# A change to a kernel

A Trainium2 kernel in Tile. Each change is traced through the code before it is run; then its result is given, and at the end why.

## The inputs

From the reference program:

~~~python
D_MODEL = 1024
BATCH = 1
SEQ = 512
DEPTH = 1
CHUNK = 64
N_META = 16
META_PAD = CHUNK - N_META
Q_BLOCK = 128
FOX_HEADS = 8
FOX_HEAD_DIM = 64
FOX_WIDTH = FOX_HEADS * FOX_HEAD_DIM
GDN_HEADS = 8
GDN_HEAD_DIM = 64
GDN_WIDTH = GDN_HEADS * GDN_HEAD_DIM
GDN_CONV = 4
D_FF = 2816
FFN_CONV = 3
IN_SPLITS = (3 * FOX_WIDTH, FOX_HEADS, 3 * GDN_WIDTH, GDN_WIDTH, GDN_HEADS, GDN_HEADS, 2 * D_MODEL)
IN_WIDTH = 3 * FOX_WIDTH + FOX_HEADS + 4 * GDN_WIDTH + 2 * GDN_HEADS + 2 * D_MODEL
RMS_EPS = 1e-6
NEG_INF = -1e30
kernel_name = "hybrid_fox_gdn_convffn_meta"
_first_inputs = setup_inputs
_narrow_inputs = setup_inputs
~~~

The reference program's inputs, by name, type and shape:

~~~text
x: float32 [1, 512, 1024]
meta_tokens: float32 [16, 1024]
w_in: float32 [1, 1024, 5656]
fgt_bias: float32 [1, 8]
gdn_conv_w: float32 [1, 4, 1536]
gdn_a_log: float32 [1, 8]
gdn_dt_bias: float32 [1, 8]
gdn_norm_w: float32 [1, 64]
gate_bias: float32 [1, 2048]
w_branch_fox: float32 [1, 512, 1024]
w_branch_gdn: float32 [1, 512, 1024]
w_out: float32 [1, 1024, 1024]
norm_mix_w: float32 [1, 1024]
norm_ffn_w: float32 [1, 1024]
ffn_w_up: float32 [1, 1024, 5632]
ffn_conv_w: float32 [1, 3, 5632]
ffn_conv_b: float32 [1, 5632]
ffn_w_down: float32 [1, 2816, 1024]
norm_final_w: float32 [1024]
~~~

## The kernel

This version passes the check below. Parts that the changes do not touch are left out, as marked.

~~~python
import math
from contextlib import ExitStack, nullcontext
import numpy as np
import concourse.bass as bass
import concourse.tile as tile
from concourse import mybir
from concourse._compat import with_exitstack
from concourse.bass_isa import ReduceOp
from concourse.masks import make_identity
F32 = mybir.dt.float32
F32R = mybir.dt.float32r
I32 = mybir.dt.int32
# ... lines 13 to 17 left out
P = 128
D = 1024
KT = D // P
T = 528
NM = 16
OFF = 14
TO = T - OFF
# ... lines 25 to 27 left out
NCH = 9
C = 64
TP = NCH * C
EPS = 1e-6
GATES = list(range(8, 16)) + list(range(8))
TMPB = {'y': 2, 'cv': 2, 'th': 1, 'sq': 1}
SZB = 2
SOLVEP = 300
BF_A = 3
BFM = (0, 1, 3)
BPARTS = 1
INORDER = ()
W0K = 2
CC_AT = 1
N_WARM = 8
LAG = 0
X_AHEAD = 1
XPRIO = 1000
CSTQ = 1
# ... lines 47 to 53 stand in the diff
SOON_W = 200
SOON_E = 200
SOON_B = 100
F2B = 4
# ... lines 58 to 78 stand in the diff
        if dbg is not None:
            dbg(nc, name, ap)
    keep = ctx.enter_context(tc.tile_pool(name="keep", bufs=1))
    wraw = ctx.enter_context(tc.tile_pool(name="wraw", bufs=3))
    whi = ctx.enter_context(tc.tile_pool(name="whi", bufs=2))
    wlo = ctx.enter_context(tc.tile_pool(name="wlo", bufs=2))
    dram = ctx.enter_context(tc.tile_pool(name="dram", bufs=1, space=DRAM))
    mmp = ctx.enter_context(tc.tile_pool(name="mmp", bufs=3, space=PSUM))
    cst = keep.tile([P, C_N], F32, name="cst")
    prm = keep.tile([P, PG_N], F32, name="prm")
    ident = keep.tile([P, P], F32, name="ident")
    ones = keep.tile([P, P], F32, name="ones")
    epsb = keep.tile([P, 2], F32, name="epsb")
    dve.memset(ones, 1.0)
    dve.memset(epsb[:, 0:1], EPS)
    dve.memset(epsb[:, 1:2], 64.0 * EPS)
    make_identity(nc, ident)
    warm = mmp.tile([P, 512], F32, tag="mm", name="ps_warm")
    for i in range(N_WARM):
        pe.matmul(warm[:, 0:P], ident, ident, start=True, stop=True)
    def weights(src, k, name, eng=None, parts=1, cut=True):
        n = k * P
        raw = wraw.tile([P, 8 * P], F32, tag="raw", name=f"raw_{name}")
        hi = whi.tile([P, 8 * P], F32R, tag="hi", name=f"hi_{name}")
        lo = wlo.tile([P, 8 * P], F32R, tag="lo", name=f"lo_{name}")
        step = n // parts
# ... lines 105 to 107 left out
        with tc.high_priority(offset=SOON_W):
            for a in range(0, n, step):
                act.activation(hi[:, a:a + step], raw[:, a:a + step], AF.Copy)
                (eng or dve).tensor_tensor(lo[:, a:a + step], raw[:, a:a + step], hi[:, a:a + step].bitcast(F32), op=ALU.subtract)
        return hi, lo
    def product(ps, wh, wl, xh, xl, k0, k, a, b, first=True, last=True, w0=0):
        for i in range(k):
            ws = slice((w0 + i) * P, (w0 + i + 1) * P)
            pe.matmul(ps, wh[:, ws], xh[:, k0 + i, a:b], start=first and i == 0, stop=False)
            pe.matmul(ps, wh[:, ws], xl[:, k0 + i, a:b], start=False, stop=False)
            pe.matmul(ps, wl[:, ws], xh[:, k0 + i, a:b], start=False, stop=last and i == k - 1)
# ... lines 119 to 123 left out
    def norm_scale(pl, y, parts, n):
        v = pl.tile([P, n], F32, tag="nv", bufs=1, name="nv")
        t = pl.tile([P, n], F32, tag="nt", bufs=1, name="nt")
        for ps, a, b in parts:
            act.activation(y[:, a:b], ps, AF.Ln, scale=1.0 / D, bias=epsb[:, 0:1])
            dve.tensor_scalar(v[:, a:b], ps, 1.0 / D, EPS, op0=ALU.mult, op1=ALU.add)
        act.activation(y, y, AF.Exp, scale=-0.5)
        dve.tensor_tensor(t, y, y, op=ALU.mult)
        dve.scalar_tensor_tensor(t, t, -0.5, v, op0=ALU.mult, op1=ALU.mult)
        dve.scalar_tensor_tensor(y, t, 1.5, y, op0=ALU.add, op1=ALU.mult)
    ld = dram.tile([NCH, 4, P, C], F32, name="ld")
# ... lines 135 to 140 left out
    qd = dram.tile([12, P, T], F32, name="qd")
# ... lines 142 to 145 left out
    def bank(tag, name):
        return gps.tile([P, 512], F32, tag=tag, name=name, bufs=2 if tag == "a" else 3)
# ... lines 148 to 150 left out
    xh = projp.tile([P, KT, T], F32R, name="xh")
    xl = projp.tile([P, KT, T], F32R, name="xl")
    rstd = projp.tile([P, T], F32, name="rstd")
    rstdh = projp.tile([P, T], F32, name="rstdh")
    HALF = ((0, 264), (264, T))
    HALFO = ((OFF, OFF + 258), (OFF + 258, T))
    early = [(0, p) for p in range(4)] + [(1, g) for g in GATES[:N_EARLY]]
    early[X_AT:X_AT] = [(2, j) for j in range(3, 3 + N_FOX)]
    order, rest = list(range(9)), [(13, 17, 33)[kind] + i for kind, i in early]
    for step in PLAN.split():
# ... lines 161 to 166 left out
    for p in range(4):
        order += [33 + j for j in range(max(3 * p, 3 + N_FOX), 3 * p + 3)]
        order += [late_gates.pop(0) for _ in range(min(LATE[p], len(late_gates)))]
    order += late_gates
    ready, begun = {}, {}
    def w_in_tile(i):
        ready[i] = weights(w_in[i].rearrange("p k c -> p (k c)"), KT, f"in{i}", dve)
    def begin(i, halves, banks="mm"):
# ... lines 175 to 179 left out
        for h, (a, b) in enumerate(halves):
            tag = banks if isinstance(banks, str) else banks[h]
            ps = mmp.tile([P, 512], F32, tag="mm", name=f"ps_in{i}") if tag == "mm" else bank(tag, f"ps_in{i}")
# ... lines 183 to 194 left out
    with tc.tile_pool(name="inp", bufs=1) as inp:
        xr = inp.tile([P, KT, T], F32, name="xr")
        nc.scalar.dma_start(prm, par)
        w01, raw01 = [], []
        for i in range(2):
            raw01.append(wraw.tile([P, 8 * P], F32, tag="raw", name=f"raw_in{i}"))
            w01.append((inp.tile([P, 8 * P], F32R, name="hi_in0"), inp.tile([P, 8 * P], F32R, name="lo_in0")) if i == 0 else
                       (whi.tile([P, 8 * P], F32R, tag="hi", name="hi_in1"), wlo.tile([P, 8 * P], F32R, tag="lo", name="lo_in1")))
# ... lines 203 to 212 left out
        for k in range(KT):
            g = prm[:, PG_MIX + k:PG_MIX + k + 1]
            with tc.high_priority(offset=XPRIO):
                act.activation(xh[:, k, :], xr[:, k, :], AF.Copy, scale=g)
                if k in w01_at:
                    for i in range(2):
                        hi, lo = w01[i]
                        act.activation(hi[:, w01_at[k]], raw01[i][:, w01_at[k]], AF.Copy)
                dve.scalar_tensor_tensor(xl[:, k, :], xr[:, k, :], g, xh[:, k, :].bitcast(F32), op0=ALU.mult, op1=ALU.subtract)
                if k in w01_at:
                    for i in range(2):
                        hi, lo = w01[i]
# ... lines 225 to 240 left out
        parts = []
# ... lines 242 to 267 left out
        act.activation(gt, gt, AF.Tanh, bias=gbh[:, i:i + 1])
# ... lines 269 to 289 left out
    def fox_tiles(pl, pairs):
# ... lines 291 to 293 left out
        for h2 in range(2):
# ... lines 295 to 297 left out
        pool.tensor_copy(vh[:, :, 1, :], ones[:, 0:1].unsqueeze(2).broadcast_to([P, 5, C]))
# ... lines 299 to 304 left out
    def fox_q(p):
# ... lines 306 to 314 left out
        for h2 in range(2):
            r, q = slice(h2 * C, (h2 + 1) * C), slice((1 - h2) * C, (2 - h2) * C)
            act.activation(QH[r, h2, :], qf[r, 2:TO], AF.Copy)
            act.activation(QH[q, h2, :], qf[r, 2:TO], AF.Copy)
            dve.tensor_tensor(QL[r, h2, :], qf[r, 2:TO], QH[r, h2, :].bitcast(F32), op=ALU.subtract)
    def fox_k(p):
# ... lines 321 to 324 left out
        if 0 < p and 3 * p + 1 < 3 + N_FOX:
            nc.sync.dma_start(kf[:, 0:T], qd[3 * p + 1, :, 0:T])
# ... lines 327 to 329 left out
        for h2 in range(2):
            r, q = slice(h2 * C, (h2 + 1) * C), slice((1 - h2) * C, (2 - h2) * C)
            act.activation(KS[r, h2, 0:T], kf[r], AF.Copy)
            dve.tensor_tensor(KS[q, h2, 0:T], kf[r], KS[r, h2, 0:T].bitcast(F32), op=ALU.subtract)
    def fox_v(p):
        vf = fox.tmp(f"vf{p}")
        VH, VL = fox.vh[p], fox.vl[p]
        def evac(ps, a, b):
            dve.tensor_tensor(vf[:, a:b], ps, rstd[:, a:b], op=ALU.mult)
        if 0 < p and 3 * p + 2 < 3 + N_FOX:
            nc.sync.dma_start(vf[:, 0:T], qd[3 * p + 2, :, 0:T])
        else:
            project(35 + 3 * p, HALF, evac)
        pv = fox.bank("ps_fv")
        pw = fox.bank("ps_fw")
        for j in range(4):
            pe.transpose(pv[:, j * P:(j + 1) * P], vf[:, j * P:(j + 1) * P], ident)
        pe.transpose(pw[0:NM, 0:P], vf[:, SEQ:T], ident)
        act.activation(fox.vt[p], pv[0:NM, 0:P], AF.Copy)
        for ps, js, n in ((pv, slice(0, 4), P), (pw, slice(4, 5), NM)):
            src = ps[0:n, 0:(js.stop - js.start) * P].rearrange("p (j a c) -> p j a c", a=2, c=C)
            hi, lo = VH[0:n, js, 0:3:2, :], VL[0:n, js, 0:3:2, :]
            act.activation(hi, src, AF.Copy)
            dve.tensor_tensor(lo, src, hi.bitcast(F32), op=ALU.subtract)
    def fox_scores(p, h2):
# ... lines 355 to 357 left out
        for j, (c0, n, m0, dw, so, po) in enumerate(KTL):
            np_ = P if j < 4 else NM
            ps = fox.bank("ps_s")
            ks = slice(j * P, j * P + np_)
            pe.matmul(ps[0:np_, m0:], ks_[:, h2, ks], qh[:, h2, m0:], start=True, stop=False)
            pe.matmul(ps[0:np_, m0:], ks_[:, h2, ks], ql[:, h2, m0:], start=False, stop=True)
            nb = negc[0:np_, j, h:h + 1]
            mask = cst[0:np_, C_M0:C_M0 + dw] if j == 0 else cst[0:np_, C_M1:C_M1 + dw]
            dve.scalar_tensor_tensor(s[0:np_, so:so + dw], ps[0:np_, c0:c0 + dw], nb, mask,
                                     op0=ALU.add, op1=ALU.add)
            if n > dw:
                act.activation(s[0:np_, so + dw:so + n], ps[0:np_, c0 + dw:], AF.Identity, bias=nb)
            if j == 1:
                if MXC:
                    act.activation(mx[:, 0:c0], s[:, 0:c0], AF.Copy)
# ... lines 373 to 379 left out
        for j, (c0, n, m0, dw, so, po) in enumerate(KTL):
            np_ = P if j < 4 else NM
            dve.tensor_tensor(s[0:np_, so:so + n], s[0:np_, so:so + n], mb[0:np_, c0:], op=ALU.subtract)
        act.activation(s[:, 0:1328], s[:, 0:1328], AF.Exp, scale=0.5)
        act.activation(s[0:NM, 1328:], s[0:NM, 1328:], AF.Exp, scale=0.5)
        return s
    def fox_values(p, h2, s, den):
        VH, VL, PH, PL = fox.vh[p], fox.vl[p], PHb[h2], PLb[h2]
        r, q = slice(h2 * C, (h2 + 1) * C), slice((1 - h2) * C, (2 - h2) * C)
        for np_, a, b, po in ((P, 0, 1184, 0), (P, 1184, 1328, 1296), (NM, 1328, NS, 1440)):
            hi, lo = PH[0:np_, po:po + b - a], PL[0:np_, po:po + b - a]
            act.activation(hi, s[0:np_, a:b], AF.Copy)
            dve.tensor_tensor(lo, s[0:np_, a:b], hi.bitcast(F32), op=ALU.subtract)
        o = fps.tile([P, 512], F32, tag="o", bufs=2, name="ps_fo")
        vs = slice(h2, h2 + 2)
        for j, (c0, n, m0, dw, so, po) in enumerate(KTL):
            pr = slice(po - (c0 - m0), po + n)
            for t, (v, w) in enumerate(((VH, PH), (VH, PL), (VL, PH))):
                pe.matmul(o[:, m0:], v[:, j, vs, :].rearrange("p a c -> p (a c)"), w[:, pr],
                          start=j == 0 and t == 0, stop=j == 4 and t == 2)
        n = 1 if p < 3 else C
        act.activation(den[r.start:r.start + n], o[q.start:q.start + n], AF.Copy)
        act.activation(ofT[r, p, 2:], o[r], AF.Copy)
    with ExitStack() as gctx:
        gp = gctx.enter_context(tc.tile_pool(name="gp", bufs=1))
        subp = proj_ctx.enter_context(tc.tile_pool(name="sp", bufs=1, side="right"))
        ep_ctx = ExitStack()
        ep = ep_ctx.enter_context(tc.tile_pool(name="ep", bufs=1, side="right"))
        def tmp(tag, name):
            return ep.tile([P, T], F32, tag=tag, name=name, bufs=TMPB[tag])
        def main(ap):
            return ap.rearrange("p (n c) -> p n c", c=C)
        hmE = ep.tile([104, P], F32R, name="hmE")
        pool.memset(hmE.bitcast(F32), 0.0)
        dve.tensor_copy(hmE[0:40].rearrange("p (a b) -> p a b", b=C),
# ... lines 415 to 423 stand in the diff
        R1, R2, KB, AB = [], [], [], ep.tile([104, 2, TP], F32R, name="AB")
        def chunk_constants():
            for i in range(2):
                r1 = ep.tile([104, 4, 2, C], F32R, name=f"r1_{i}")
                pool.tensor_tensor(r1, cst[0:104, C_R1:C_R1 + 128].rearrange("p (b c) -> p b c", b=2).unsqueeze(1).broadcast_to([104, 4, 2, C]),
                                   cst[0:104, C_PM:C_PM + 4].unsqueeze(2).unsqueeze(3).broadcast_to([104, 4, 2, C]), op=ALU.mult)
                R1.append(r1)
                r2 = ep.tile([104, 2, C], F32R, name=f"r2_{i}")
                pool.tensor_tensor(r2, cst[0:104, C_R2:C_R2 + C].unsqueeze(1).broadcast_to([104, 2, C]),
                                   cst[0:104, C_HM2:C_HM2 + 2].unsqueeze(2).broadcast_to([104, 2, C]), op=ALU.mult)
                R2.append(r2)
                kb = ep.tile([P, 4, P], F32, name=f"kb_{i}")
# ... lines 436 to 442 stand in the diff
        def evac_small(ps, a, b):
            t = VB.rearrange("p a b c -> p (a b c)")[:, 512 + a:512 + b]
            dve.tensor_tensor(t[0:72, :b - a], ps[0:72, :], rstd[0:72, a:b], op=ALU.mult)
            sc, bi = cst[0:72, C_SG:C_SG + 1], sbs
            if a == 0:
                act.activation(xs[:, 0:NM], t[0:72, 0:NM], AF.Identity, scale=sc, bias=bi)
                act.activation(xs[:, P:P + 248], t[0:72, NM:264], AF.Identity, scale=sc, bias=bi)
            else:
                act.activation(xs[:, P + 248:], t[0:72, :264], AF.Identity, scale=sc, bias=bi)
        project(0, HALF, evac_small)
        W = 5 * 24
        ps = bank("a", "ps_t")
        for j in range(5):
            pe.transpose(ps[:, j * 72:(j + 1) * 72], xs[:, j * P:(j + 1) * P], ident[0:72, 0:72])
        sx, sp, se, s2, sr = (og[:, 640 + i * W:640 + (i + 1) * W] for i in range(5))
        sx, sp = (t.rearrange("p (a b) -> p a b", b=24) for t in (sx, sp))
        for g in range(3):
            dve.tensor_copy(sx[:, :, g * 8:(g + 1) * 8],
                            ps[:, 0:360].rearrange("p (j g) -> p j g", g=72)[:, :, g * 32:g * 32 + 8])
        sxf = sx.rearrange("p a b -> p (a b)")
        act.activation(se, sxf, AF.Abs)
        act.activation(se, se, AF.Exp, scale=-1.0)
        dve.tensor_scalar(s2, se, 2.0, None, op0=ALU.add)
        dve.reciprocal(s2, s2)
        dve.tensor_tensor(se, se, s2, op=ALU.mult)
        dve.tensor_tensor(s2, se, se, op=ALU.mult)
        dve.tensor_scalar(sr, s2, 1.0 / 17, None, op0=ALU.mult)
        for m in (15, 13, 11, 9, 7, 5, 3):
            dve.scalar_tensor_tensor(sr, sr, 1.0 / m, s2, op0=ALU.add, op1=ALU.mult)
        dve.tensor_scalar(s2, se, 2.0, None, op0=ALU.mult)
# ... lines 473 to 506 stand in the diff
        CUT = NM + 256
        def gdn_tile(kind, pair, ss=None):
            idx = kind * 4 + pair
            y = tmp("y", f"y{idx}")
            def evac(ps, a, b):
                dve.tensor_tensor(y[:, a:b], ps, rstdh[:, a:b], op=ALU.mult)
            project(1 + idx, HALF, evac)
            cw = prm[:, PG_GC + 4 * idx:PG_GC + 4 * idx + 4]
            a = tmp("cv", f"cv{idx}")
            act.activation(a, y[:, 0:T], AF.Copy, scale=cw[:, 3:4])
            for j in range(1, 4):
                dve.scalar_tensor_tensor(a[:, j:], y[:, 0:T - j], cw[:, 3 - j:4 - j], a[:, j:],
                                         op0=ALU.mult, op1=ALU.add)
            th = tmp("th", f"th{idx}")
            act.activation(th, a, AF.Tanh)
            if kind == 2:
                dve.scalar_tensor_tensor(a, th, 1.0, a, op0=ALU.add, op1=ALU.mult)
                return a
            d0, d1 = kq[:, pair, kind, 0, 0:NM], kq[:, pair, kind, 1:, :]
            dve.scalar_tensor_tensor(d0, th[:, 0:NM], 1.0, a[:, 0:NM], op0=ALU.add, op1=ALU.mult)
            dve.scalar_tensor_tensor(d1, main(th[:, NM:]), 1.0, main(a[:, NM:]), op0=ALU.add, op1=ALU.mult)
            sq = tmp("sq", f"sq{idx}")
            sqh, sql = (subp.tile([P, 1024], F32R, tag=t, name=n)[:, 0:T] for t, n in (("LS", f"sqh{idx}"), ("X", f"sql{idx}")))
            for t in (sqh, sq):
                act.activation(t[:, 0:NM], d0, AF.Square)
                act.activation(main(t[:, NM:T]), d1, AF.Square)
            dve.tensor_tensor(sql, sq, sqh.bitcast(F32), op=ALU.subtract)
            sel = selR[:, pair * 8:pair * 8 + 8]
            for i, t in enumerate((sqh, sql)):
                first, last = pair == 0 and i == 0, pair == 3 and i == 1
                pe.matmul(ss[0][0:8, 0:CUT], sel, t[:, 0:CUT], start=first, stop=last)
# ... lines 538 to 544 stand in the diff
                    t0 = NM + i * P if w == P else 0
                    pe.transpose(pv[0:w, i * P:(i + 1) * P], v[:, t0:t0 + w], ident)
                for i in range(2 if w == P else 1):
                    ns, r, w2 = slice(1 + i, NCH, 2) if w == P else slice(0, 1), slice(i * C, i * C + min(w, C)), min(w, C)
# ... lines 549 to 596 stand in the diff
            r1, r2, kb = R1[n % 2], R2[n % 2], KB[n % 2]
            for p in range(4):
                act.activation(r1[0:40, p], AB[0:40, :, cols].bitcast(F32), AF.Copy, scale=cst[0:40, C_PM + p:C_PM + p + 1])
            for h2 in range(2):
                act.activation(r2[64:104, h2], AB[64:104, 0, cols].bitcast(F32), AF.Copy, scale=cst[64:104, C_HM2 + h2:C_HM2 + h2 + 1])
            for h2 in range(2):
                rows = slice(h2 * C, (h2 + 1) * C)
                act.activation(kb[rows, :, rows], kq[rows, :, 0, n, :], AF.Copy)
            r1f = r1.rearrange("p a b c -> p (a b c)")
            pd = bank("a", "ps_d")
            pe.matmul(pd, r2.rearrange("p a b -> p (a b)"), r1f, start=True, stop=True)
            dx = ep.tile([P, 512], F32, tag="dx", bufs=2, name="dx")
            act.activation(dx, pd, AF.Exp)
            pa = bank("b", "ps_e")
            pe.matmul(pa, hmE, r1f, start=True, stop=True)
            ex = ep.tile([P, 512], F32, tag="ex", bufs=2, name="ex")
            act.activation(ex, pa, AF.Exp)
            pk = bank("b", "ps_kk")
            for p in range(4):
                pe.matmul(pk[:, p * P:(p + 1) * P], kb[:, p, :], kq[:, p, :, n, :],
                          start=True, stop=True)
            dve.tensor_tensor(LA[:, n].rearrange("p a b c -> p (a b c)"), pk, dx, op=ALU.mult)
            if n % 2 == 0 and n < NCH - 1:
                pt = bank("a", "ps_kt")
                for p in range(4):
                    pe.transpose(pt[:, p * P:(p + 1) * P], kq[:, p, 0, n:n + 2, :].rearrange("p a b -> p (a b)"), ident)
# ... lines 623 to 630 stand in the diff
            dve.tensor_tensor(kqn, kqn, ex.rearrange("p (a b c) -> p a b c", a=4, b=2), op=ALU.mult)
        LA2 = LA.rearrange("p n q w c -> p (n q) w c")
        def solve(L, Y, m, sub):
            np_ = L.shape[0]
            pool.memset(Y, 0.0)
            pool.memset(Y.rearrange("p a b -> p (a b)")[:, 0::m + 1], 1.0)
            for j in range(m - 1):
                w = m - 1 - j
                t = sub()[0:np_, 0:(j + 1) * w].rearrange("p (a b) -> p a b", b=w)
                dve.tensor_tensor(t, L[:, j, j + 1:].unsqueeze(1).broadcast_to([np_, j + 1, w]),
                                  Y[:, 0:j + 1, j:j + 1].broadcast_to([np_, j + 1, w]), op=ALU.mult)
                dve.tensor_tensor(Y[:, 0:j + 1, j + 1:], Y[:, 0:j + 1, j + 1:], t, op=ALU.subtract)
        def solve_meta():
            L0, X0 = (subp.tile([P, 1024], F32, tag=t, name=n)[0:8, 0:256].rearrange("p (a b) -> p a b", b=16)
                      for t, n in (("LS", "L0"), ("X", "X0")))
# ... lines 646 to 649 left out
            for h2 in range(2):
                nc.sync.dma_start(LA[h2 * C:h2 * C + 16, 0, :, 0, 0:16],
                                  x0d[h2 * 4:h2 * 4 + 4].rearrange("m s c -> s m c"))
        TZ = gp.tile([P, 32, 32], F32, name="TZ")
        def solve_blocks(_):
            LS, X = (subp.tile([P, 1024], F32, tag=n, name=n).rearrange("p (a b) -> p a b", b=32) for n in ("LS", "X"))
# ... lines 656 to 658 left out
            with tc.high_priority(offset=SOLVEP):
                solve(LS, X, 32, lambda: subp.tile([P, 256], F32, tag="sub", name="sub"))
                act.activation(LS[0:C], X[0:C].rearrange("p s c -> p c s"), AF.Copy)
            nc.sync.dma_start(td, LS[0:C])
            nc.sync.dma_start(xd, X)
# ... lines 664 to 669 left out
        def join_blocks(g):
            ms = range(g * 16, g * 16 + 16)
            pz = bank("a", "ps_z3")
# ... lines 673 to 676 left out
            for r in range(0, P, C):
                act.activation(TZ[r + 32:r + C, ms.start:ms.stop], pz[r + 32:r + C].rearrange("p (a b) -> p a b", b=32),
                               AF.Copy, scale=-1.0)
            pz = bank("a", "ps_z4")
# ... lines 681 to 684 left out
            for r in range(0, P, C):
                act.activation(LA2[r:r + 32, 4 + ms.start:4 + ms.stop, 0, 32:],
                               pz[r:r + 32].rearrange("p (a b) -> p a b", b=32), AF.Copy)
        S = gp.tile([P, 4, C], F32, name="S")
        ssn_, rsn_, rsv_ = (gp.tile([P, 3, 3, 4], F32, name=n) for n in ("ssn", "rsn", "rsv"))
        rst_ = gp.tile([P, 3, 3, 4], F32, name="rst")
        ON = []
        def heads(ps, o, lhsT, rhs, pairs, start=True, stop=True):
            for p in pairs:
                for h2 in range(2):
                    rows = slice(h2 * C, (h2 + 1) * C)
                    pe.matmul(ps[rows, o + p * C:o + (p + 1) * C], lhsT(rows, p), rhs[rows, p, :],
                              start=start is True or start == p, stop=stop, skip_group_check=start is not True)
        def chunk_step(n):
            p1, p2 = bank("b", "ps_1"), bank("b", "ps_2")
            kt = KTn[n] if n < NCH - 1 else None
            vn = gp.tile([P, 4, C], F32, tag="vn", bufs=2, name="vn")
            scd = r = None
            if n:
                r = gp.tile([P, 4, C], F32, tag="r", bufs=2, name="r")
                if n < NCH - 1:
                    scd = gp.tile([P, 4, C], F32, tag="scd", bufs=2, name="scd")
                    dve.tensor_tensor(scd, S, cd[:, :, n:n + 1].broadcast_to([P, 4, C]), op=ALU.mult)
            with tc.high_priority(offset=URGENT):
                for g in range(0, 4, GRP):
                    pairs, ps, pc = range(g, g + GRP), slice(g, g + GRP), slice(g * C, (g + GRP) * C)
                    if n:
                        heads(p1, 0, lambda rows, p: kq[rows, p, 0, n, :], S, pairs)
                        dve.tensor_tensor(r[:, ps], VB[:, n, ps], p1[:, pc].rearrange("p (a b) -> p a b", b=C), op=ALU.subtract)
                    heads(p1, 256, lambda rows, p: LA[rows, n, p, 0, :], r if n else VB[:, 0], pairs)
                    if n:
                        heads(p2, 0, lambda rows, p: kq[rows, p, 1, n, :], S, pairs, start=0, stop=False)
                    act.activation(vn[:, ps].rearrange("p a b -> p (a b)"), p1[:, 256 + g * C:256 + (g + GRP) * C], AF.Copy)
                    if n < NCH - 1:
                        heads(p1, 0, lambda rows, p: kt[rows, p, :], vn, pairs)
                        src = p1[:, pc].rearrange("p (a b) -> p a b", b=C)
                        if n:
                            dve.tensor_tensor(S[:, ps], scd[:, ps], src, op=ALU.add)
                        else:
                            dve.tensor_copy(S[:, ps], src)
            heads(p2, 0, lambda rows, p: LA[rows, n, p, 1, :], vn, range(4), start=None if n else 0)
            o = gp.tile([P, 256], F32, tag="o", bufs=4, name="o")
            act.activation(o, p2[:, 0:256], AF.Copy)
            sq = gp.tile([P, 256], F32, tag="osq", name="osq")
            act.activation(sq, o, AF.Square)
            dve.tensor_reduce(ssn_[:, n // 3, n % 3, :], sq.rearrange("p (a b) -> p a b", b=C), axis=AX.X, op=ALU.add)
            ON.append(o)
        def chunk_norm(i):
            ssn, rsn, rsv, t = (t[:, i] for t in (ssn_, rsn_, rsv_, rst_))
            dve.tensor_scalar(rsv, ssn, 1.0 / C, EPS, op0=ALU.mult, op1=ALU.add)
            dve.tensor_scalar(t.bitcast(I32), rsv.bitcast(I32), 1, None, op0=ALU.logical_shift_right)
            dve.tensor_scalar(rsn.bitcast(I32), t.bitcast(I32), -1.0, float(0x5f3759df), op0=ALU.mult, op1=ALU.add)
            for _ in range(3):
                dve.tensor_tensor(t, rsn, rsn, op=ALU.mult)
                dve.scalar_tensor_tensor(t, t, -0.5, rsv, op0=ALU.mult, op1=ALU.mult)
                dve.scalar_tensor_tensor(rsn, t, 1.5, rsn, op0=ALU.add, op1=ALU.mult)
        def chunk_out(n):
            o = ON[n]
            o3 = o.rearrange("p (a b) -> p a b", b=C)
            dve.tensor_tensor(o3, o3, rsn_[:, n // 3, n % 3, :].unsqueeze(2).broadcast_to([P, 4, C]), op=ALU.mult)
            po = bank("a", "ps_o")
            for j in range(2):
                pe.transpose(po[:, j * P:(j + 1) * P], o[:, j * P:(j + 1) * P], ident)
            lo, w, first = (0, 2, OFF) if n == 0 else (2 + (n - 1) * C, C, 0)
            sz = gp.tile([P, 4, C], F32, tag="sz", bufs=SZB, name="sz")[:, :, 0:w]
            nc.sync.dma_start(sz, zd[:, :, lo:lo + w].rearrange("q p c -> p q c"))
            dve.scalar_tensor_tensor(ogT[:, :, lo:lo + w],
                                     po[:, 0:256].rearrange("p (a b) -> p a b", b=C)[:, :, first:first + w],
                                     prm[:, PG_NW:PG_NW + 1], sz, op0=ALU.mult, op1=ALU.mult)
# ... lines 754 to 793 left out
    with ExitStack() as fctx:
# ... lines 795 to 797 left out
        fps = fps_ctx.enter_context(tc.tile_pool(name="fps", bufs=1, space=PSUM, reuse_waits="tile"))
# ... lines 799 to 810 left out
        fox.pool, fox.bufs = fp, 2
        fox.tmp = lambda name: (fox.fx.tile([P, T], F32, tag="tmp", bufs=2, name=name) if name in FXT
                                else f2.tile([P, T], F32, tag="tmp", name=name))
        fox.bank = lambda name: fps.tile([P, 512], F32, tag="s", bufs=3, name=name)
# ... lines 815 to 818 left out
        for h2 in range(2):
# ... lines 820 to 896 left out
        dve.tensor_tensor(lo, src, hi.bitcast(F32), op=ALU.subtract)
# ... lines 898 to 912 left out
    for e in range(KT):
        wh, wl, w0 = branch_weights(w_bg, "bg", e)
# ... lines 915 to 924 left out
    h2 = late.tile([P, KT, TO], F32, name="h2")
# ... lines 926 to 928 left out
    with ExitStack() as bctx:
# ... lines 930 to 950 left out
        for e in range(KT):
            wh, wl, w0, pss = begun_bf.pop(e, None) or (*branch_weights(w_bf, "bf", e), None)
# ... lines 953 to 986 left out
        parts = []
        for a, b in HO:
            ps = mmp.tile([P, 512], F32, tag="mm", name="ps_n2")[:, :b - a]
            pe.matmul(ps, ones, acc[:, a:b], start=True, stop=True)
            parts.append((ps, a, b))
        with tc.high_priority():
            norm_scale(bp, rstd2, parts, TO)
        note("h2", h2.rearrange("p a b -> p (a b)"))
    rb_ctx.close()
    mix_ctx.close()
    with ExitStack() as uctx:
# ... lines 998 to 1003 left out
        def up_tile(i):
            wh, wl = weights(w_up[i].rearrange("p k c -> p (k c)"), KT, f"up{i}")
# ... lines 1006 to 1010 left out
            w = prm[:, PG_FC + 3 * i:PG_FC + 3 * i + 3]
            o = utmp(f"v{i}")[:, 0:SEQ]
            act.activation(o, y[:, 2:], AF.Identity, scale=w[:, 2:3], bias=prm[:, PG_FB + i:PG_FB + i + 1])
            dve.scalar_tensor_tensor(o, y[:, 1:TO - 1], w[:, 1:2], o, op0=ALU.mult, op1=ALU.add)
            dve.scalar_tensor_tensor(o, y[:, 0:SEQ], w[:, 0:1], o, op0=ALU.mult, op1=ALU.add)
            return o
        for f in range(FT):
# ... lines 1018 to 1022 left out
            if f == 0:
                note("act0", g)
        acc = ap.tile([P, SEQ], F32, name="acc3")
        rstd3 = ap.tile([P, SEQ], F32, name="rstd3")
        def down_weights(e, c):
            k0, kn = ((0, 8), (8, 8), (16, 6))[c]
            return k0, kn, weights(w_down[e, :, k0:k0 + kn].rearrange("p k c -> p (k c)"), kn, f"dn{e}_{c}")
        def residual(e, ps, a, b):
            h3 = h2[:, e, 2 + a:2 + b]
            dve.tensor_tensor(h3, h3, ps, op=ALU.add)
            if e == 0:
                act.activation(acc[:, a:b], h3, AF.Square)
            else:
                sq = utmp("sq3")[:, 0:b - a]
                act.activation(sq, h3, AF.Square)
                if e < KT - 1 or a == 0:
                    pool.tensor_tensor(acc[:, a:b], acc[:, a:b], sq, op=ALU.add)
            act.activation(h3, h3, AF.Copy, scale=prm[:, PG_FIN + e:PG_FIN + e + 1])
            return sq if e else None
        ln_exp_table()
        for e in range(KT - 1):
            ps = mmp.tile([P, 512], F32, tag="mm", name="ps_dn")
            for c in range(3):
                k0, kn, (wh, wl) = down_weights(e, c)
                product(ps, wh, wl, fh, fl, k0, kn, 0, SEQ, first=c == 0, last=c == 2)
            residual(e, ps, 0, SEQ)
        dw = {}
        def last_half(a, b, parts):
            for c, i, n in parts:
                if c not in dw or (a and c == 0):
                    dw[c] = down_weights(KT - 1, c)
                k0, kn, (wh, wl) = dw[c]
                first, last = (c, i) == (2 if a else 0, 0), (c, i + n) == ((0, 8) if a else (2, 6))
                product(ps[a], wh, wl, fh, fl, k0 + i, n, a, b, first=first, last=last, w0=i)
        def scaled(i, a, b):
            h3 = h2[:, 2 * i:2 * i + 2, 2 + a:2 + b]
            dve.tensor_tensor(h3, h3, rstd3[:, a:b].unsqueeze(1).broadcast_to([P, 2, b - a]), op=ALU.mult)
            (nc.sync if i % 2 else nc.scalar).dma_start(out[:, 2 * i:2 * i + 2, a:b], h3)
        ps = {a: mmp.tile([P, 512], F32, tag="mm", name="ps_dn")[:, 0:256] for a in (0, 256)}
# ... lines 1062 to 1065 left out
        with tc.high_priority():
            residual(KT - 1, ps[0], 0, 256)
            with behind(pe):
                pe.matmul(pn[0], ones, acc[:, 0:256], start=True, stop=True)
# ... lines 1070 to 1073 left out
        pe.matmul(pn[256], ones, acc[:, 256:SEQ], start=True, stop=False)
        last_half(256, SEQ, TAIL2)
        with tc.high_priority():
            sq = residual(KT - 1, ps[256], 256, SEQ)
            pe.matmul(pn[256], ones, sq, start=False, stop=True)
# ... lines 1079 to 1085 left out
def _tiles(w):
    k, n = w.shape
    return np.ascontiguousarray(w.reshape(k // P, P, n // P, P).transpose(2, 1, 0, 3))
def _twos(t):
    n, p, k, m = t.shape
    return np.ascontiguousarray(t.reshape(n // 2, 2, p, k, m).transpose(0, 2, 1, 3, 4).reshape(n // 2, p, 2 * k, m))
def _cols(v):
    return v.reshape(-1, P).T
def _constants():
    r = np.arange(P)
    live = (r % 32) < 8
    hm = (live[:, None] & ((r % 2)[:, None] == np.arange(2))).astype(np.float32)
    pm = (live[:, None] & (((r % 8) // 2)[:, None] == np.arange(4))).astype(np.float32)
    sg = np.where(r < 64, -1.0, 1.0).astype(np.float32)[:, None]
    sel = (np.arange(8)[None, None, :] == 2 * np.arange(4)[None, :, None] + (r // C)[:, None, None])
    s, c = (r % C)[:, None], np.arange(C)[None, :]
    rows = np.concatenate([np.arange(8, 32), np.arange(40, 64), np.arange(72, 88)])
    mask = np.zeros((P, 2, C))
    mask[rows] = np.stack([np.where(s[:C] < c, 0.0, NEG), np.where(s[:C] <= c, 0.0, NEG)], 1)
    pick = np.zeros((P, C))
    pick[rows] = np.eye(C)
    pm[rows], hm2 = 1.0, hm.copy()
    hm2[rows] = 1.0
    lhs, rhs = live & (r < C), live & (r >= C)
# ... lines 1110 to 1119 stand in the diff
    w = a["w_in"][0]
    small = np.zeros((D, P), np.float32)
    small[:, 0:8] = w[:, 1536:1544]
    small[:, 32:40] = w[:, 3592:3600]
    small[:, 64:72] = w[:, 3600:3608]
    q0 = 1544
    chan = np.arange(512).reshape(2, 2, 2, C).transpose(0, 2, 1, 3).reshape(-1)
    fox = [w[:, j * 512 + p * P:j * 512 + (p + 1) * P] for p in range(4) for j in range(3)]
    w_in = np.concatenate([small, w[:, q0 + 512:q0 + 1024], w[:, q0:q0 + 512], w[:, q0 + 1024:q0 + 1536],
                           w[:, 3080:3592][:, chan], w[:, 3608:5656]] + fox, 1)
    up = a["ffn_w_up"][0].reshape(D, 2, FT, P).transpose(0, 2, 1, 3).reshape(D, 2 * DFF)
    fc = a["ffn_conv_w"][0].reshape(3, 2, FT, P).transpose(3, 2, 1, 0).reshape(P, 2 * FT * 3)
    fb = a["ffn_conv_b"][0].reshape(2, FT, P).transpose(2, 1, 0).reshape(P, 2 * FT)
    gcw = a["gdn_conv_w"][0].reshape(4, 3, 4, P)[:, [1, 0, 2]].transpose(3, 1, 2, 0).reshape(P, 48)
# ... lines 1134 to 1141 stand in the diff
    return {
        "xT": np.ascontiguousarray(x.T.reshape(KT, P, T).transpose(1, 0, 2)),
        "w_in": _tiles(w_in),
        "w_bg": _twos(_tiles(a["w_branch_gdn"][0][chan])),
        "w_bf": _twos(_tiles(a["w_branch_fox"][0])),
        "w_out": _tiles(a["w_out"][0]),
# ... lines 1148 to 1156 stand in the diff
    nc = bacc.Bacc("TRN2", target_bir_lowering=False, num_devices=1)
    arrays = layout(inputs)
    args = [nc.dram_tensor(n, arrays[n].shape, F32, kind="ExternalInput").ap() for n in _INS]
    out = nc.dram_tensor("out", (P, KT, SEQ), F32, kind="ExternalOutput").ap()
    with tile.TileContext(nc, schedule_with_timeline_sim=True) as tc:
        hybrid_block(tc, *args, out)
    r = run_bass_kernel_spmd(nc, [arrays], core_ids=[0])
    got = r.results[0]["out"]
    return np.ascontiguousarray(got.transpose(2, 1, 0).reshape(1, SEQ, D))
~~~

## The check

Each version is built for the chip and then run in the instruction-level simulator with its race detector on. The run must end, and the outputs must be finite and agree with the reference within bounds. A version can fail by a data race, a semaphore race, a deadlock, NaN or inf, wrong values, a read of memory that it has not written, or a refusal by the build. The simulator fills memory that was never written with NaN and refuses most reads of bytes that still belong to an earlier tile. Tile gives a tile its slot at its first write; tiles of one tag take their slots in the order in which the code first writes them, while other ready work may be reordered; a deadlock over slots is found when the kernel is built. The race detector takes semaphore waits and drains, with what follows from them, as order. Queue order serves between TensorE's matmuls and transposes, except in the row-tile case below; on another engine it does not order a compute instruction's write after an earlier compute instruction's read, whatever the distance. It also counts as data races, when nothing orders them, two engines on one PSUM bank and 32-partition quadrant, reads included; two matmuls from different row tiles of one tiling mode into one bank and quadrant; and two Pool instructions in which different Q7 cores both read or both write the same 16 partitions, the cores being counted from each operand's start partition. A wait on an engine's compute instruction covers its earlier compute instructions. Most reads of SBUF or PSUM bytes last written under another tensor's name are refused, padding included.

## Change 1, to the kernel above

~~~diff
--- before.py
+++ after.py
@@ -47,7 +47,7 @@
 MXC = 1
 FQP = 200000
 FXT = ("qf2", "kf2")
-LATE = (0, 3, 3, 2)
+LATE = (1, 3, 2, 2)
 BEHIND = 0
 URGENT = 100000
 FOXP = 100000
@@ -58,21 +58,24 @@
 GRP = 4
 N_EARLY = 11
 N_FOX = 3
-X_AT = 4
+X_AT = 6
 TAIL1 = [(2, 0, 6), (1, 0, 2)]
 TAIL2 = [(1, 2, 6), (0, 0, 8)]
 TAIL_N = 1
-PLAN = "p0 m v0 p1 v1 v2 p2 p3 p4 p5 v3 p6 p7 p8 f t0 F F s0 f f q0 f u0 k0 f u1 w0 f s1 f f s2 s3 s4 s5 f a0 f f F f s6 a1 f s7 s8 f f"
+PLAN = "p0 m v0 p1 v1 v2 p2 p3 p4 p5 v3 p6 p7 p8 f t0 F F s0 f f f q0 f u0 k0 u1 w0 f s1 f f s2 s3 s4 s5 f a0 f f F F s6 a1 f s7 s8 f f"
 NEG = -1e30
 LN_EXP = "natural_log_exp_and_others"
-PG_MIX, PG_FFN, PG_FIN, PG_GB, PG_SB, PG_AL, PG_NW = 0, 8, 16, 24, 40, 41, 42
-PG_GC, PG_FC, PG_FB = 43, 91, 223
-PG_N = 267
+PG_MIX, PG_FFN, PG_FIN, PG_GB, PG_SB, PG_AL, PG_NW = 0, 8, 16, 24, 40, 41, 49
+PG_GC, PG_FC, PG_FB = 50, 98, 230
+PG_N = 274
 C_HM, C_PM, C_SG, C_SEL, C_M0, C_M1, C_HM2, C_R1, C_R2, C_AB = 0, 2, 6, 7, 39, 151, 279, 281, 409, 473
 C_N = 601
+AR = 104
+T_X = 6 * 128
+T_M = T_X + 5 * 2 * AR
 @with_exitstack
 def hybrid_block(ctx: ExitStack, tc: tile.TileContext, xT, w_in, w_bg, w_bf, w_out, w_up, w_down,
-                 par, consts, out, dbg=None):
+                 par, consts, tabs, out, dbg=None):
     nc = tc.nc
     act, dve, pool, pe = nc.scalar, nc.vector, nc.gpsimd, nc.tensor
     def note(name, ap):
@@ -415,9 +418,8 @@
                         cst[0:40, C_HM:C_HM + 2].unsqueeze(2).broadcast_to([40, 2, C]))
         selR = ep.tile([P, 32], F32R, name="selR")
         pool.tensor_copy(selR, cst[:, C_SEL:C_SEL + 32])
-        nA = gp.tile([8, 1], F32, name="nA")
-        act.activation(nA, prm[0:8, PG_AL:PG_AL + 1], AF.Exp)
-        dve.tensor_scalar(nA, nA, -1.0, None, op0=ALU.mult)
+        eA = gp.tile([P, 8], F32, name="eA")
+        act.activation(eA, prm[:, PG_AL:PG_AL + 8], AF.Exp)
         sbs = gp.tile([72, 1], F32, name="sbs")
         dve.tensor_tensor(sbs, prm[0:72, PG_SB:PG_SB + 1], cst[0:72, C_SG:C_SG + 1], op=ALU.mult)
         VB = gp.tile([P, NCH, 4, C], F32, name="VB")
@@ -436,7 +438,7 @@
                 pool.memset(kb, 0.0)
                 KB.append(kb)
             for w in range(2):
-                pool.tensor_copy(main(AB[:, w]), cst[0:104, C_AB + w * C:C_AB + (w + 1) * C].unsqueeze(1).broadcast_to([104, NCH, C]))
+                pool.tensor_copy(AB[:, w, NM:C], cst[0:104, C_AB + w * C + NM:C_AB + (w + 1) * C])
         og = ogT.rearrange("p a b -> p (a b)")
         xs = og[0:72, 0:5 * P]
         pool.memset(xs[:, 0:P], 0.0)
@@ -473,34 +475,63 @@
         dve.scalar_tensor_tensor(sr, sr, 1.0, s2, op0=ALU.add, op1=ALU.mult)
         dve.scalar_tensor_tensor(sp.rearrange("p a b -> p (a b)"), sxf, 0.0, sr, op0=ALU.max, op1=ALU.add)
         LA = gp.tile([P, NCH, 4, 2, C], F32, name="LA")
-        rows = LA.rearrange("p a b c d -> p (a b c d)")
-        lf, lnb, g, smask, cs, c528, gc, lnk = (rows[0:8, i * TP:(i + 1) * TP] for i in range(8))
-        lnq = lf
-        psm = bank("a", "ps_m")
-        for gi, (row, sc) in enumerate(((lf, -1.0), (lnb, -1.0), (g, nA))):
-            pr = bank("a", "ps_r")
-            pe.transpose(psm[0:8, gi * P:(gi + 1) * P], sp[:, 0, gi * 8:(gi + 1) * 8], ident)
-            for j in range(4):
-                pe.transpose(pr[0:8, j * P:(j + 1) * P], sp[:, j + 1, gi * 8:(gi + 1) * 8], ident)
-            dve.tensor_scalar(row[:, 0:NM], psm[0:8, gi * P:gi * P + NM], sc, None, op0=ALU.mult)
-            dve.tensor_scalar(row[:, NM:C], psm[0:8, gi * P + NM:gi * P + C], 0.0, None, op0=ALU.mult)
-            dve.tensor_scalar(row[:, C:], pr[0:8, :], sc, None, op0=ALU.mult)
-        pool.memset(smask, 1.0)
-        dve.tensor_tensor_scan(cs, smask, lf, 0.0, op0=ALU.mult, op1=ALU.add)
-        dve.tensor_copy(c528[:, 0:NM], cs[:, 0:NM])
-        dve.tensor_copy(c528[:, NM:T], cs[:, C:])
-        pool.memset(main(smask)[:, :, 0:1], 0.0)
-        dve.tensor_tensor_scan(gc, smask, g, 0.0, op0=ALU.mult, op1=ALU.add)
+        LAf = LA.rearrange("p a b c d -> p (a b c d)")
+        tab = LAf[:, 2304:2304 + T_M + 1]
+        nc.sync.dma_start(tab, tabs)
+        within, later0, later1, upto, in0, in1 = (tab[:, i * P:(i + 1) * P] for i in range(6))
+        X = tab[:, T_X:T_M].rearrange("p (j w r) -> p j w r", w=2, r=AR)
+        dve.tensor_scalar(sp[:, 0], sp[:, 0], tab[:, T_M:T_M + 1], None, op0=ALU.mult)
+        sp0, sp1, sp2 = (sp[:, :, i * 8:(i + 1) * 8] for i in range(3))
+        at = 640 + 5 * W
+        g, gc, gb, gl, t0, t1 = (og[:, at + i * 40:at + (i + 1) * 40].rearrange("p (j h) -> p j h", h=8) for i in range(6))
+        before = og[:, at + 240:at + 272].rearrange("p (j h) -> p j h", h=8)
+        dve.scalar_tensor_tensor(g, sp2, -1.0, eA.unsqueeze(1).broadcast_to([P, 5, 8]), op0=ALU.mult, op1=ALU.mult)
+        dve.tensor_copy(before[:, 0], sp0[:, 0])
+        for j in range(1, 4):
+            dve.tensor_tensor(before[:, j], before[:, j - 1], sp0[:, j], op=ALU.add)
         negc = mixp.tile([P, 5, 8], F32, name="negc")
         ps = bank("a", "ps_c")
-        for j in range(5):
-            w = min(P, T - j * P)
-            pe.transpose(ps[0:w, j * 8:(j + 1) * 8], c528[:, j * P:j * P + w], ident[0:8, 0:8])
-        dve.tensor_scalar(negc[:, 0:4], ps[:, 0:32].rearrange("p (a b) -> p a b", b=8), -2.0, None, op0=ALU.mult)
-        dve.tensor_scalar(negc[0:16, 4], ps[0:16, 32:40], -2.0, None, op0=ALU.mult)
-        note("c528", c528[:, 0:T])
-        note("gc", gc)
-        note("lnb", lnb)
+        for k, (lhs, rhs, a, b) in enumerate(((later0, sp0[:, 1:5], 0, 4), (upto, sp0[:, 0:1], 0, 1),
+                                              (later1, sp0[:, 1:5], 1, 5), (ones, before, 1, 5))):
+            pe.matmul(ps[:, a * 8:b * 8], lhs, rhs, start=k == 0, stop=k == 3, skip_group_check=True)
+        act.activation(negc.rearrange("p a b -> p (a b)"), ps[:, 0:40], AF.Copy, scale=2.0)
+        ps = bank("a", "ps_g")
+        for k, lhs in enumerate((within, in0, in1)):
+            pe.matmul(ps[:, k * 40:(k + 1) * 40], lhs, g, start=True, stop=True)
+        act.activation(gc.rearrange("p a b -> p (a b)"), ps[:, 0:40], AF.Copy)
+        tot = ps[:, 40:120].rearrange("p (i j h) -> p i j h", i=2, h=8)
+        cd = gp.tile([P, 4, NCH], F32, name="cd")
+        for h2 in range(2):
+            r = slice(h2 * C, (h2 + 1) * C)
+            act.activation(cd[r, :, 0], tot[r, 0, 0, h2:8:2], AF.Exp)
+            for i in range(2):
+                act.activation(cd[r, :, 1 + i:NCH:2], tot[r, i, 1:5, h2:8:2].rearrange("p j a -> p a j"), AF.Exp)
+        for i in range(2):
+            r = slice(i * C, (i + 1) * C)
+            dve.tensor_tensor(gl[r], tot[r, i], gc[r], op=ALU.subtract)
+        dve.tensor_tensor(gb, gc, sp1, op=ALU.subtract)
+        tokf = gp.tile([P, 5, 2, 8], F32, name="tokf")
+        act.activation(tokf[:, :, 0, :], sp1, AF.Exp, scale=-1.0)
+        def token_log(kind, ss, sc):
+            row, bi = xs[0:8], epsb[0:8, kind:kind + 1]
+            act.activation(row[:, 0:NM], ss[0][0:8, 0:NM], AF.Ln, scale=sc, bias=bi)
+            act.activation(row[:, P:P + 256], ss[0][0:8, NM:CUT], AF.Ln, scale=sc, bias=bi)
+            act.activation(row[:, P + 256:], ss[1][0:8, 0:256], AF.Ln, scale=sc, bias=bi)
+            ps = bank("a", "ps_l")
+            for j in range(5):
+                pe.transpose(ps[:, j * 8:(j + 1) * 8], row[:, j * P:(j + 1) * P], ident[0:8, 0:8])
+            return ps[:, 0:40].rearrange("p (j h) -> p j h", h=8)
+        def to_rows(w, parts, n):
+            for t, c in parts:
+                hi = X[:, :, w, c:c + 8]
+                dve.tensor_copy(hi.bitcast(F32R), t)
+                dve.tensor_tensor(X[:, :, w, c + 32:c + 40].bitcast(F32R), t, hi, op=ALU.subtract)
+            ps, pm = bank("a", "ps_x"), bank("a", "ps_xm")
+            for j in range(1, 5):
+                pe.transpose(ps[0:n, (j - 1) * P:j * P], X[:, j, w, 0:n], ident)
+            pe.transpose(pm[0:n, 0:P], X[:, 0, w, 0:n], ident)
+            act.activation(AB[0:n, w, C:], ps[0:n, :], AF.Copy)
+            act.activation(AB[0:n, w, 0:NM], pm[0:n, 0:NM], AF.Copy)
         kq = gp.tile([P, 4, 2, NCH, C], F32, name="kq")
         pool.memset(kq[:, :, :, 0, NM:], 0.0)
         pool.memset(VB[:, 0], 0.0)
@@ -538,7 +569,6 @@
                 pe.matmul(ss[1][0:8, 0:256], sel, t[:, CUT:], start=first, stop=last)
         def v_tile(p):
             v = gdn_tile(2, p)
-            beta = tokf[:, :, 0, :].rearrange("p n (a b) -> p n a b", b=2)[:, :, p, :]
             for m, w in ((4, P), (1, NM)):
                 pv = bank("a", "ps_vt")
                 for i in range(m):
@@ -549,48 +579,29 @@
                     for h2 in range(2):
                         dve.tensor_tensor(VB[h2 * C:h2 * C + w2, ns, p, :],
                                           pv[r, 0:m * P].rearrange("p (n h c) -> p n h c", h=2, c=C)[:, :, h2, :],
-                                          beta[0:w2, ns, h2].unsqueeze(2).broadcast_to([w2, m, C]), op=ALU.mult)
+                                          tokf[r, 1:5, 0, 2 * p + h2].unsqueeze(2).broadcast_to([w2, m, C]) if w == P else
+                                          tokf[0:w2, 0:1, 0, 2 * p + h2].unsqueeze(2).broadcast_to([w2, m, C]), op=ALU.mult)
         if CC_AT < 0:
             with behind(pool):
                 chunk_constants()
-        for kind, row, sc in ((0, lnk, 1.0), (1, lnq, 64.0)):
+        for kind, sc in ((0, 1.0), (1, 64.0)):
             ss = [bank("b", "ps_ss"), bank("b", "ps_ss")]
             for pair in range(4):
                 gdn_tile(kind, pair, ss)
             if kind == CC_AT:
                 with behind(pool):
                     chunk_constants()
-            bi = epsb[0:8, kind:kind + 1]
-            act.activation(row[:, 0:C], ss[0][0:8, 0:C], AF.Ln, scale=sc, bias=bi)
-            act.activation(row[:, C:C + 256], ss[0][0:8, NM:CUT], AF.Ln, scale=sc, bias=bi)
-            act.activation(row[:, C + 256:], ss[1][0:8, 0:256], AF.Ln, scale=sc, bias=bi)
+            ln = token_log(kind, ss, sc)
+            if kind == 0:
+                dve.scalar_tensor_tensor(t0, ln, -0.5, gb, op0=ALU.mult, op1=ALU.add)
+                dve.scalar_tensor_tensor(t1, ln, -0.5, gc, op0=ALU.mult, op1=ALU.subtract)
+                dve.scalar_tensor_tensor(gl, ln, -0.5, gl, op0=ALU.mult, op1=ALU.add)
+                act.activation(tokf[:, :, 1, :], gl, AF.Exp)
+                to_rows(0, ((t0, 0), (t1, 64)), AR)
+            else:
+                dve.scalar_tensor_tensor(t0, ln, -0.5, gc, op0=ALU.mult, op1=ALU.add)
+                to_rows(1, ((t0, 0),), 40)
         note("kq", kq.rearrange("p a b c d -> p (a b c d)"))
-        ar, br, kl = [g, smask], cs, c528
-        bh = ep.tile([8, TP], F32R, tag="bh", bufs=1, name="bh")
-        dve.tensor_tensor(kl, gc, lnb, op=ALU.add)
-        dve.scalar_tensor_tensor(ar[0], lnk, -0.5, kl, op0=ALU.mult, op1=ALU.add)
-        dve.scalar_tensor_tensor(ar[1], lnq, -0.5, gc, op0=ALU.mult, op1=ALU.add)
-        dve.scalar_tensor_tensor(br, lnk, -0.5, gc, op0=ALU.mult, op1=ALU.subtract)
-        dve.tensor_tensor(main(kl), main(br), main(gc)[:, :, C - 1:C].broadcast_to([8, NCH, C]), op=ALU.add)
-        for w in range(2):
-            dve.tensor_copy(AB[0:8, w], ar[w])
-            dve.tensor_tensor(AB[32:40, w], ar[w], AB[0:8, w].bitcast(F32), op=ALU.subtract)
-        dve.tensor_copy(bh, br)
-        dve.tensor_copy(AB[64:72, 0], bh.bitcast(F32))
-        dve.tensor_tensor(AB[96:104, 0], br, bh.bitcast(F32), op=ALU.subtract)
-        tokf = gp.tile([C, NCH, 2, 8], F32, name="tokf")
-        ps = bank("a", "ps_f")
-        for n in range(NCH):
-            for w, row in enumerate((lnb, kl)):
-                pe.transpose(ps[0:C, (n * 2 + w) * 8:(n * 2 + w + 1) * 8], row[:, n * C:(n + 1) * C], ident[0:8, 0:8])
-        act.activation(tokf, ps[0:C, 0:144].rearrange("p (a b c) -> p a b c", a=NCH, b=2), AF.Exp)
-        cdr = gp.tile([8, 4, NCH], F32, name="cdr")
-        dve.tensor_tensor(cdr, main(gc)[:, :, C - 1].unsqueeze(1).broadcast_to([8, 4, NCH]),
-                          cst[0:8, C_PM:C_PM + 4].unsqueeze(2).broadcast_to([8, 4, NCH]), op=ALU.mult)
-        ps = bank("a", "ps_cd")
-        pe.matmul(ps[:, 0:36], hmE[0:8].bitcast(F32), cdr.rearrange("p a b -> p (a b)"), start=True, stop=True)
-        cd = gp.tile([P, 4, NCH], F32, name="cd")
-        act.activation(cd.rearrange("p a b -> p (a b)"), ps[:, 0:36], AF.Exp)
         KTn = []
         def chunk_pre(n):
             cols = slice(n * C, (n + 1) * C)
@@ -623,8 +634,9 @@
                 for i in range(2):
                     kt = gp.tile([P, 4, C], F32, tag="kt", bufs=NCH - 1, name="kt")
                     ptv = pt[i * C:(i + 1) * C].rearrange("p (a b c) -> p a b c", b=2, c=C)
+                    tr = slice(0, C) if n + i == 0 or (n + i) % 2 else slice(C, P)
                     for h2 in range(2):
-                        f = tokf[:, n + i, 1, :].rearrange("p (a b) -> p a b", b=2)[:, :, h2].unsqueeze(2).broadcast_to([C, 4, C])
+                        f = tokf[tr, (n + i + 1) // 2, 1, h2:8:2].unsqueeze(2).broadcast_to([C, 4, C])
                         dve.tensor_tensor(kt[h2 * C:(h2 + 1) * C], ptv[:, :, h2, :], f, op=ALU.mult)
                     KTn.append(kt)
             kqn = kq[:, :, :, n, :]
@@ -1110,10 +1122,15 @@
     r1, r2 = mask + rhs[:, None, None], pick + lhs[:, None]
     ab = np.where((r < 32)[:, None, None], mask, 0.0)
     ab[72:88, 0] = pick[72:88]
+    ab[:8] = NEG
     m0 = np.where(r[:, None] <= np.arange(112)[None, :] + NM, 0.0, NEG)
     m1 = np.where(r[:, None] <= np.arange(128)[None, :], 0.0, NEG)
     parts = [hm, pm, sg, sel.reshape(P, 32), m0, m1, hm2, r1.reshape(P, 2 * C), r2, ab.reshape(P, 2 * C)]
-    return np.ascontiguousarray(np.concatenate([q.astype(np.float32) for q in parts], 1))
+    t, u = r[:, None], r[None, :]
+    sums = [(t <= u) & (t // C == u // C), t <= u - NM, t <= u + P - NM, t <= u, t + 0 * u < C, t + 0 * u >= C]
+    abt = np.tile(ab[:AR].transpose(2, 1, 0), (2, 1, 1))
+    tabs = [*sums, np.tile(abt[:, None], (1, 5, 1, 1)).reshape(P, -1), t < NM]
+    return [np.ascontiguousarray(np.concatenate([q.astype(np.float32) for q in p], 1)) for p in (parts, tabs)]
 def layout(inputs):
     a = {k: np.asarray(v) for k, v in inputs.items()}
     x = np.concatenate([a["meta_tokens"], a["x"][0]], 0)
@@ -1134,8 +1151,7 @@
     sb = np.zeros((P, 1), np.float32)
     sb[0:8, 0] = a["fgt_bias"][0]
     sb[64:72, 0] = a["gdn_dt_bias"][0]
-    al = np.zeros((P, 1), np.float32)
-    al[0:8, 0] = a["gdn_a_log"][0]
+    al = np.broadcast_to(a["gdn_a_log"][0], (P, 8))
     nw = np.concatenate([a["gdn_norm_w"][0]] * 2)[:, None]
     par = np.concatenate([_cols(a["norm_mix_w"][0]), _cols(a["norm_ffn_w"][0]), _cols(a["norm_final_w"]),
                           _cols(a["gate_bias"][0]), sb, al, nw, gcw, fc, fb], 1)
@@ -1148,9 +1164,10 @@
         "w_up": _tiles(up),
         "w_down": _tiles(a["ffn_w_down"][0]),
         "par": np.ascontiguousarray(par),
-        "consts": _constants(),
+        "consts": _constants()[0],
+        "tabs": _constants()[1],
     }
-_INS = ["xT", "w_in", "w_bg", "w_bf", "w_out", "w_up", "w_down", "par", "consts"]
+_INS = ["xT", "w_in", "w_bg", "w_bf", "w_out", "w_up", "w_down", "par", "consts", "tabs"]
 def kernel(**inputs):
     import concourse.bacc as bacc
     from concourse.bass_utils import run_bass_kernel_spmd
~~~

### Trace

1. Hunks in order.
 - `LATE`, `X_AT` and `PLAN` reorder work. `PG_*` widens `al` to 8 columns. `AR`, `T_X`, `T_M` and a `tabs` argument are new.
 - `nA` becomes `eA` [128,8].
 - The constant copy into `AB` shrinks to columns 16 to 63.
 - The row-layout scans become a token-layout block: `tab` inside `LA`, scratch in `og`, banks `ps_c`, `ps_g`, `ps_l`, `ps_x`, `ps_xm` of tag "a".
 - `tokf` is [128,5,2,8], and `cd` comes from `tot`. `v_tile`, the kind loop and `kt` follow the new layout.
 - On the host, `ab[:8] = NEG`, `tabs` and `al` change.

2. Parameter offsets. `al` occupies 41:49, `nw` 49, `gcw` 50:98, `fc` 98:230 (132 columns) and `fb` 230:274. This matches `PG_N = 274`.

3. Table size. `T_X` = 768 and `T_M` = 768 + 1040 = 1808, so `tab` has 1809 columns. The host builds 6·128 + 5·2·104 + 1 = 1809. In `LA` (4608 floats) it spans 2304:4113, which is inside.
 - The `LA` tile's first write is the DMA, so every later read uses the same tensor name. `chunk_pre` writes of `LA[:, n]` for n ≥ 4 are traced after the `to_rows` reads, and Tile tracks that WAR.

4. Scratch in `og`. `W` = 120, so the softplus buffers end at 1240. Six blocks of 40 end at 1480 and `before` ends at 1512. `ogT` as indexed has 4 × 514 = 2056 columns if its length is `TO`; its allocation is left out. `chunk_out` writes it later, tracked on the same tensor.

5. Do padding tokens leak? `pool.memset(xs[:, 0:P], 0.0)` leaves columns 16 to 127 zero, so their softplus is finite. `dve.tensor_scalar(sp[:, 0], ..., tab[:, T_M:T_M + 1]...)` multiplies by t < 16, so they become 0. Closed.

6. Run `negc`. `later0` (t ≤ u−16) times tiles 1..4 goes to columns 0:32 with `start`. That clears the bank's bits and sets those columns.
 - `upto` accumulates into 0:8. `later1` (t ≤ u+112) adds to 8:32 and overwrites 32:40, whose bits are clear. `ones` with `before` adds to 8:40.
 - For j=0, row 20: meta (all 16) plus main tokens 0..4, which is token 20. For j=2: `before[1]` = meta + main tile 0, `later1` gives main tile 1 up to u+112, and `later0` gives main tile 2 up to u−16. Correct.
 - For j=4, only rows below 16 are read, where `later0` would add nothing. Is an unset PSUM column read? Column 32:40 is written by `later1`, so no.
 - Sign: c = −sum of softplus, and −2c = +2·sum. This matches `scale=2.0`.

7. `ps_g`: three closed groups at columns 0, 40 and 80. A later `start` clears bits, not data, and the Trainium skill's PSUM page says nothing is lost where a finished group is not added to again.
 - `within` sums inside each 64-half. `in0` and `in1` broadcast half totals to all 128 rows.
 - `cd[r, :, 1 + i:NCH:2]`: i=0 gives chunks 1,3,5,7 and i=1 gives 2,4,6,8, four each, against tiles 1..4. Head slice `h2:8:2` gives four pairs. Chunk 0 uses tile 0, half 0. All 9 columns are written.
 - `gl[r] = tot[r, i] - gc[r]` has one PSUM input and equal starts, so it is legal.

8. Signs of rows. g = −sp2·exp(a_log), as with the old `nA`. `gb` = gc − sp1 equals the old gc + lnb. t0 = −0.5·ln + gb is the old `ar[0]`, t1 the old `br`, and `gl` the old `kl`. For kind 1, t0 = −0.5·ln + gc is `ar[1]`. All agree.

9. `token_log`: 16 columns to 0:16, `NM:CUT` (256) to 128:384, and 256 to 384:640. Columns 16:128 are still zero from the memset, so the transposes read written bytes.
 - Could the banks deadlock? Tag "a" has two buffers. `ps_l` takes one and `ps_x` the other; `ps_xm` waits for `ps_l`. All readers of `ln` (t0, t1, gl) are emitted before `to_rows` and need no later bank. No cycle.

10. `to_rows`: `X` columns 0:8 and 32:40 (and 64:72, 96:104 for t1) hold hi and lo. The remaining columns hold `ab[r, w, t % 64]` from the host: (64,2,104), tiled to 128 and then over five tiles. Transposed with n=104, they fill `AB[0:104, 0]`; with n=40, `AB[0:40, 1]`.
 - Is `AB[40:104, 1]` outside 16:64 read unwritten? `r1` reads `AB[0:40, :, cols]` and `r2` reads `AB[64:104, 0, cols]`, so it is not.
 - Does the constant copy, run at kind 1, overwrite kind 0's rows? It writes only `NM:C`, whereas `to_rows` writes `0:NM` and `C:`. Disjoint.

11. Chunk 0 padding. Rows 0..7 are now NEG there; the lo rows are 0. `pd` and `pa` become about −1e30 to −2e30, finite, and Exp gives 0. NEG times a zero selector is 0, not NaN. Padding rows s of `r2` have 0 in place of `br`, and the mask excludes s > c for real columns. `kq` padding was zeroed, so products stay 0.

12. `tokf`. In `v_tile`, half i gives partitions i·64 and chunks 1+i, 3+i, and so on, matching tiles 1:5; meta uses rows 0:16 of tile 0.
 - In `kt`: chunk 0 → tile 0, rows 0:64; chunk 1 → tile 1, low; chunk 2 → (3)//2 = 1, high; chunk 7 → 4, low. Correct.
 - Except for chunk 0, `ptv` and `f` start in different halves. Is that the two-quadrant hang? The Trainium skill's VectorE page limits that to two SBUF tensor inputs, and `ptv` is in PSUM.

13. Removed names: `bh`, `cdr`, `c528`, `lnk` have no printed reader left. Space shrinks slightly there; `eA` and `prm` add about 60 bytes.

14. Reordering. f and F together number 18 in both plans (15+3, now 14+4), which equals 4+11+3 early entries. `LATE` sums to 8 both times against 5 late gates. The lines interpreting `PLAN` and the gates are left out, so only the count can be tested; it balances.

15. Forecast. The riskiest new access is the mixed-column accumulation in `ps_c`; `start=k == 0` with columns 32:40 untouched until `later1` closes it. No fault was found, and the unseen plan interpreter leaves some doubt. The version should pass.

Verdict before the run: it passes the check (chance of passing: 86 in 100).

### Result

The version passed the check. It also gave the right result on a Trainium2 chip.

## Why change 1 passed

A near version produced NaN or inf:

~~~text
NonfiniteError: sub0_1149 has 3 nonfinite elements, 1.3392857142857142%
~~~

From that version to this one:

~~~diff
--- before.py
+++ after.py
@@ -439,5 +439,5 @@
                 KB.append(kb)
             for w in range(2):
-                pool.tensor_copy(AB[:, w, 0:C], cst[0:104, C_AB + w * C:C_AB + (w + 1) * C])
+                pool.tensor_copy(AB[:, w, NM:C], cst[0:104, C_AB + w * C + NM:C_AB + (w + 1) * C])
         og = ogT.rearrange("p a b -> p (a b)")
         xs = og[0:72, 0:5 * P]
@@ -1123,4 +1123,5 @@
     ab = np.where((r < 32)[:, None, None], mask, 0.0)
     ab[72:88, 0] = pick[72:88]
+    ab[:8] = NEG
     m0 = np.where(r[:, None] <= np.arange(112)[None, :] + NM, 0.0, NEG)
     m1 = np.where(r[:, None] <= np.arange(128)[None, :], 0.0, NEG)
~~~

The easiest place to break is `AB` on the meta columns of chunk 0. `to_rows(0, ...)` writes `AB[0:n, w, 0:NM]` at kind 0. `chunk_constants()` is traced only at kind 1, since `CC_AT = 1`. Tile keeps that write order, so the constant copy lands on finished rows. `pool.tensor_copy(AB[:, w, NM:C], ...)` spares columns 0:16; `to_rows(1, ...)` comes later and fills w=1.

The near version copied `0:C`. Rows 0:8, 32:40, 64:72 and 96:104 of `ab` were zero there, so the hi parts and the lo parts of t0 and t1 were lost for w=0. The exponent became 0 where the mask allows it, and the `-0.5*ln` normalisation vanished from `LA[:, 0, :, 0]`. The message's 3 nonfinite elements at 1.339% mean 224 elements, which is 8·28. That fits a product inside the 8-partition meta solve with m=16: 2·14 (j=1) or 14·2 (j=13). Growth to overflow late in the solve, at j=13, is likely; the tile name `sub0` is not printed.

`ab[:8] = NEG` guards the padding columns: a zero there would leave exp(br_s) times a zeroed `kq`, which could be inf times 0. The near version with only the copy corrected is not run.

The deciding rule comes from the code: a later whole-block write replaces earlier rows.

The trace in hindsight. The forecast was right. Step 10 decided it: it asks whether the constant copy overwrites kind 0's rows and answers with `NM:C` against `0:NM` and `C:`; the near version had the same `to_rows` writes but lacked the `NM:C` bound. Step 11 followed `NEG` through Exp to 0 and so covered the second differing line, without saying what a zero there would risk. Step 15 ranked `ps_c` as riskiest, while the near failure lay in `AB`. Step 4 rested on the left-out allocation of `ogT`, and step 14 on the left-out plan interpreter; the pass settles both doubts for this build.

To carry over. When a constant fill of a shared tile is kept but the data rows are now written earlier, compare the two column ranges and their trace order, and check which value the untouched padding keeps before an exponential.
